# A change to a kernel

A Trainium2 kernel in raw Bass. Each change is traced through the code before it is run; then its result is given, and at the end why.

## The inputs

From the reference program:

~~~python
D_MODEL = 1024
BATCH = 1
SEQ = 256
DEPTH = 2
MIX_WIDTH = D_MODEL
A_HEADS = 8
A_HEAD_DIM = 64
IDX_HEADS = 8
IDX_DIM = 64
TOPK_MAX = 256
Q_BLOCK = 128
B_HEADS = 4
B_KEY_DIM = 64
B_VAL_DIM = 128
GATE_RANK = 16
GATE_TAU = 16.0
CHUNK = 64
D_FF = 2816
N_EXPERTS = 8
TOP_K_EXPERTS = 2
MOE_BLOCK = 256
N_DENSE = (DEPTH + 1) // 2
N_MOE = DEPTH // 2
DN_ALPHA = (2 * DEPTH) ** 0.25
DN_BETA = (8 * DEPTH) ** -0.25
NORM_EPS = 1e-5
A_Q_W = A_HEADS * A_HEAD_DIM
A_K_W = A_HEAD_DIM
A_V_W = A_HEAD_DIM
I_Q_W = IDX_HEADS * IDX_DIM
I_K_W = IDX_DIM
I_W_W = IDX_HEADS
B_Q_W = B_HEADS * B_KEY_DIM
B_K_W = B_HEADS * B_KEY_DIM
B_V_W = B_HEADS * B_VAL_DIM
B_G_W = B_HEADS * B_VAL_DIM
B_A_W = GATE_RANK
SEG_WIDTHS = (A_Q_W, A_K_W, A_V_W, I_Q_W, I_K_W, I_W_W, B_Q_W, B_K_W, B_V_W, B_G_W, B_A_W)
VALUE_SEGS = (2, 8)
PROJ_WIDTH = A_Q_W + A_K_W + A_V_W + I_Q_W + I_K_W + I_W_W + B_Q_W + B_K_W + B_V_W + B_G_W + B_A_W
kernel_name = 'hybrid_dsa_gla_deepnorm_moe'
def setup_inputs(seed: int = 0) -> dict:
    key = jax.random.key(seed)
    ks = jax.random.split(key, 20)
    f32 = jnp.float32
    nrm = lambda k, shape: jax.random.normal(k, shape, f32)
    col_scale = jnp.concatenate([
        jnp.full((w,), DN_BETA if i in VALUE_SEGS else 1.0, f32) for i, w in enumerate(SEG_WIDTHS)])
    return {
        'x': nrm(ks[0], (BATCH, SEQ, D_MODEL)),
        'c': nrm(ks[1], (BATCH, D_MODEL)),
        'w_in': nrm(ks[2], (DEPTH, D_MODEL, PROJ_WIDTH)) * (D_MODEL ** -0.5) * col_scale,
        'w_a2': nrm(ks[3], (DEPTH, GATE_RANK, B_HEADS * B_KEY_DIM)) * (GATE_RANK ** -0.5),
        'b_a': 0.1 * nrm(ks[4], (DEPTH, B_HEADS * B_KEY_DIM)),
        'gla_norm_g': 1.0 + 0.1 * nrm(ks[5], (DEPTH, B_VAL_DIM)),
        'w_out': nrm(ks[6], (DEPTH, MIX_WIDTH, D_MODEL)) * (MIX_WIDTH ** -0.5) * DN_BETA,
        'w_mod': nrm(ks[7], (DEPTH, D_MODEL, 6 * D_MODEL)) * (D_MODEL ** -0.5) * 0.1,
        'b_mod': 0.01 * nrm(ks[8], (DEPTH, 6 * D_MODEL)),
        'ln_g': 1.0 + 0.1 * nrm(ks[9], (DEPTH, 2, D_MODEL)),
        'ln_b': 0.02 * nrm(ks[10], (DEPTH, 2, D_MODEL)),
        'ffn_w_gate': nrm(ks[11], (N_DENSE, D_MODEL, D_FF)) * (D_MODEL ** -0.5),
        'ffn_w_up': nrm(ks[12], (N_DENSE, D_MODEL, D_FF)) * (D_MODEL ** -0.5),
        'ffn_w_down': nrm(ks[13], (N_DENSE, D_FF, D_MODEL)) * (D_FF ** -0.5) * DN_BETA,
        'w_router': nrm(ks[14], (N_MOE, D_MODEL, N_EXPERTS)) * (D_MODEL ** -0.5),
        'b_router': 0.01 * nrm(ks[15], (N_MOE, N_EXPERTS)),
        'moe_w_gate': nrm(ks[16], (N_MOE, N_EXPERTS, D_MODEL, D_FF)) * (D_MODEL ** -0.5),
        'moe_w_up': nrm(ks[17], (N_MOE, N_EXPERTS, D_MODEL, D_FF)) * (D_MODEL ** -0.5),
        'moe_w_down': nrm(ks[18], (N_MOE, N_EXPERTS, D_FF, D_MODEL)) * (D_FF ** -0.5) * DN_BETA,
    }
def setup_inputs(seed=0):
    import zlib
    import numpy as np
    out = dict(_drawn_inputs(seed))
    spreads = {}
    factors = {'b_a': 4.067, 'b_mod': 2.701, 'b_router': 21.744}
    for name, (base, spread) in spreads.items():
        noise = np.random.default_rng([zlib.crc32(name.encode()), seed]).standard_normal(out[name].shape)
        drawn = base * np.exp(spread * noise) if base else spread * noise
        out[name] = __import__('jax').numpy.asarray(drawn.astype(out[name].dtype))
    for name, factor in factors.items():
        out[name] = (out[name] * factor).astype(out[name].dtype)
    return out
~~~

## The kernel

This version passes the check below. Parts that the changes do not touch are left out, as marked.

~~~python
from contextlib import ExitStack
import concourse.bass as bass
from concourse import mybir
F32 = mybir.dt.float32
F32R = mybir.dt.float32r
I32 = mybir.dt.int32
ALU = mybir.AluOpType
ACT = mybir.ActivationFunctionType
AX = mybir.AxisListType
P = 128
D = 1024
KT = D // P
T = 256
TT = T // P
# ... lines 15 to 21 left out
FC = 256
# ... lines 23 to 54 left out
FIRST_MOD = 2
GATES = {2: 0, 9: 1, 10: 2, 11: 3}
MOD_ROWS = [(m + FIRST_MOD, l, a, k) for m, (l, a) in enumerate(MODS) for k in range(KT)]
# ... lines 58 to 63 stand in the diff
ROW_BUF = (YC + YC + YC + HF + YC + HF + HF + [X0 + i for i in range(8)] + HF
           + (HF + YC) * 10
           + YC + HF + YC + HF + HF + [X0 + i for i in range(4)] + HF)
# ... lines 67 to 70 left out
def hybrid_decoder(nc, x, c, w_in, w_a2, b_a, gla_norm_g, w_out, w_mod, b_mod, ln_g, ln_b,
                   ffn_w_gate, ffn_w_up, ffn_w_down, w_router, b_router,
                   moe_w_gate, moe_w_up, moe_w_down, out):
    ctx = ExitStack()
    with ctx:
        top = [16640]
        def place(name, shape, dt=F32, at=None):
            size = 4
            for n in shape[1:]:
                size *= n
            size = (size + 31) // 32 * 32
            if at is None:
                at = top[0]
                top[0] += size
            return nc.alloc_sbuf_tensor_at(name, shape, dt, offset=at)
        def sem(name):
            return ctx.enter_context(nc.semaphore(name))
        x_sb = place("x_sb", [P, TT, D])
        hT_H = place("hT_H", [P, KT, T], F32R)
        hT_L = place("hT_L", [P, KT, T], F32R)
        hfull_at = top[0]
        hfull = place("hfull", [P, KT, T])
        ycat_at = top[0]
        ycat = place("ycat", [P, TT, D])
        rows_at = top[0]
        g_row = place("g_row", [P, D])
        lng_row = place("lng_row", [P, D])
        lnb_row = place("lnb_row", [P, D])
# ... lines 99 to 101 left out
        hid = place("hid", [P, 2, FC])
        silu_g = place("silu_g", [P, 2, FC])
# ... lines 104 to 113 left out
        stage = place("stage", [P, P])
        stage2 = place("stage2", [P, P])
        ln_cols = place("ln_cols", [P, 64])
        cols = place("cols", [P, P])
# ... lines 118 to 123 stand in the diff
        rstd = place("rstd", [P, TT])
        shift_n = place("shift_n", [P, TT])
        iw = place("iw", [P, TT, 8])
# ... lines 127 to 136 left out
        raw_g0 = place("raw_g0", [P, KT, FC])
        raw_u0 = place("raw_u0", [P, KT, FC])
        gu_H0 = place("gu_H0", [P, KT, 2 * FC], F32R)
        gu_L0 = place("gu_L0", [P, KT, 2 * FC], F32R)
        over = top[0]
        raw_g1 = place("raw_g1", [P, KT, FC])
        raw_u1 = place("raw_u1", [P, KT, FC])
        raw_d0 = place("raw_d0", [P, 2, D])
        raw_d1 = place("raw_d1", [P, 2, D])
        d_H = place("d_H", [P, 2, D], F32R)
        d_L = place("d_L", [P, 2, D], F32R)
# ... lines 148 to 153 stand in the diff
        aqT = place("aqT", [P, 4, T])
        iqT = place("iqT", [P, 4, T])
        akP = place("akP", [P, 2, T])
# ... lines 157 to 196 left out
        mod_first = place("mod_first", [P, KT, 2 * D], at=over)
# ... lines 198 to 210 left out
        assert over + 80 * 1024 <= end
# ... lines 212 to 219 left out
        xH0 = place("xH0", [P, D], F32R, at=rows_at)
        xH1 = place("xH1", [P, D], F32R, at=rows_at + 4096)
        xL0 = place("xL0", [P, D], F32R, at=rows_at + 8192)
        xL1 = place("xL1", [P, D], F32R, at=hfull_at + 4096)
        xH, xL = [xH0, xH1], [xL0, xL1]
        XB, XB_ORDER = ((4, 5), (6, 3)), ((0, 0), (1, 0), (1, 1), (0, 1))
        yH = place("yH", [P, D], F32R, at=hfull_at)
        yL = place("yL", [P, D], F32R, at=spare_at + 4096)
        def half(tokens, i):
            return tokens[:, 4 * i:4 * i + 4, :].rearrange("p a b -> p (a b)").rearrange("p (k n) -> p k n", k=KT)
        xgH = [half(hT_H, i) for i in range(2)]
        xgL = [half(hT_L, i) for i in range(2)]
# ... lines 232 to 238 stand in the diff
            f_guH f_guL f_gu f_silu f_hid f_t f_tH f_tL f_dH f_dL f_d
# ... lines 240 to 246 stand in the diff
        m_ld = [sem(f"s_m_ld{i}") for i in range(NRAW)]
        block = ctx.enter_context(nc.Block())
        def step_rows(q):
            n = ROWS_DENSE + sum(ROWS_AT_STEP[:q])
            return range(n, n + ROWS_AT_STEP[q])
        def row_landed(n):
# ... lines 253 to 258 stand in the diff
            return nc.tensor.matmul(out_ap, aL, bH, start=False, stop=last)
        def unit_parts(l, u):
            if u >= NIN:
# ... lines 262 to 277 left out
                total += 16 if n >= 0 and down else 32
            return total
        def slot_width(q):
# ... lines 281 to 290 stand in the diff
                    m, l, a, k = MOD_ROWS[n]
                    mix = int(n >= ROWS_MIX1)
                    before = row_before(n)
                    if before is not None:
                        sp.wait_ge(s["row_rd"], before + 1)
                    if n == 0:
                        sp.wait_ge(s["mod_ps"], 1)
# ... lines 298 to 303 left out
                    if n == ROWS_DENSE:
                        sp.wait_ge(s["hT_L"], 4)
                        sp.wait_ge(s["f_gu"], 2)
                        sp.wait_ge(s["x_ln"], 2)
                    if n == ROWS_MIX1:
                        sp.wait_ge(s["x_ln"], 4)
                    sp.dma_start(mod_row[mix][ROW_BUF[n]][:], w_mod[l, k * P:(k + 1) * P, a * D:(a + 1) * D])\
                        .then_inc(row_ld[ROW_BUF[n]], 16)
            def unit_load(l, u):
                if u >= 4:
                    sp.wait_ge(s["proj"], l * NU + u - 3)
                elif l:
                    if u < 2:
                        sp.wait_ge(s["f_guL"], 2 * (STEPS - 2))
                    elif u == 2:
                        sp.wait_ge(s["f_gu"], 2 * (STEPS - 1))
# ... lines 320 to 331 left out
            def dense_gu(q):
                if q == 0:
                    sp.wait_ge(s["yT_L"], 4)
# ... lines 335 to 347 stand in the diff
            for q in range(STEPS):
                if 1 <= q < STEPS - 1:
                    dense_gu(q + 1)
                if q >= 2:
                    sp.wait_ge(s["f_dL"], 2 * (q - 1))
                sp.dma_start(raw_d[q % 2][:], ffn_w_down[0, q * FC:(q + 1) * FC, :].rearrange("(k p) f -> p k f", p=P))\
                    .then_inc(f_ld["d"][q % 2], 16)
# ... lines 355 to 402 left out
            for t in range(TT):
                sp.wait_ge(s["x_ln"], 7 + t)
                sp.dma_start(out[0, t * P:(t + 1) * P, :], x_sb[:, t, :]).then_inc(s["stored"], 16)
            sp.wait_ge(s["stored"], 16 * TT)
        @block.gpsimd
        def _(pool):
            n = [0]
            def link(ins):
                n[0] += 1
                ins.then_inc(s["pool_chain"], 1)
# ... lines 413 to 419 stand in the diff
            link(pool.memset(ident[:], 0.0))
            link(pool.affine_select(out=ident[:], in_=ident[:], compare_op=ALU.not_equal, fill=1.0, base=0,
# ... lines 422 to 435 left out
            pool.memset(half_neg[:], -0.5).then_inc(s["const"], 1)
            pool.memset(tick[:, 0:1], 0.0).then_inc(s["m_used"], FREE)
            link(pool.memset(stage2[:], 0.0))
            pool.dma_start(stage2[0:32, :], ln_g.rearrange("l s (j p) -> (l s j) p", p=P)).then_inc(s["stage2_ld"], 16)
            pool.dma_start(stage2[32:64, :], ln_b.rearrange("l s (j p) -> (l s j) p", p=P)).then_inc(s["stage2_ld"], 16)
            def load_rows(ph):
                l, k = ph // 2, ph % 2
                pool.dma_start(lng_row[:], ln_g[l, k:k + 1, :].broadcast_to([P, D])).then_inc(s["rows_ld"], 16)
                pool.dma_start(lnb_row[:], ln_b[l, k:k + 1, :].broadcast_to([P, D])).then_inc(s["rows_ld"], 16)
            def norm_power(ph):
                for t in range(TT):
                    pool.wait_ge(s["mv"], ph * TT + t + 1)
                    link(pool.tensor_scalar(veps[:, t:t + 1], mv[:, t, 1:2], EPS, None, ALU.add))
                    link(pool.tensor_tensor(rstd[:, t:t + 1], veps[:, t:t + 1], half_neg[:, 0:1], ALU.pow))
                    pool.tensor_scalar(shift_n[:, t:t + 1], mv[:, t, 0:1], rstd[:, t:t + 1], -1.0, ALU.mult, ALU.mult)\
                        .then_inc(s["rstd"], 1)
            def gate_bias(l, a, row):
                pool.dma_start(row[:], b_mod[l:l + 1, a * D:(a + 1) * D].broadcast_to([P, D])).then_inc(s["brow_ld"], 16)
            def mixer(l):
                link(pool.memset(wa2[:], 0.0))
                pool.dma_start(wa2[0:RANK, :], w_a2[l]).then_inc(s["wa2_ld"], 16)
                pool.memset(baT[:], 0.0).then_inc(s["pads"], 1)
                for part in (qfP, qxP, ikP):
                    pool.memset(part[:], 0.0)
                pool.memset(akP[:], 0.0).then_inc(s["pads"], 1)
                if l:
                    pool.wait_ge(s["x_ln"], 4)
                load_rows(2 * l)
                pool.dma_start(gnorm[:], gla_norm_g[l:l + 1, :].broadcast_to([P, B_DV])).then_inc(s["gn_ld"], 16)
                for t in range(TT):
# ... lines 466 to 473 stand in the diff
            pool.wait_ge(s["x_ln"], 2)
            load_rows(1)
# ... lines 476 to 478 left out
            pool.wait_ge(s["mod_ps"], 10)
            gate_bias(1, 5, gate3_row)
            norm_power(2)
            pool.wait_ge(s["x_ln"], 6)
            pool.wait_ge(s["xsplitL"], 2)
            pool.memset(ycat[:], 0.0).then_inc(s["m_acc"], 4)
# ... lines 485 to 488 left out
        def _(act):
            A = nc.scalar.activation
            n = [0]
            def link(ins):
# ... lines 493 to 500 stand in the diff
                    act.wait_ge(s["proj"], l * NU + u - 2)
                elif l:
                    act.wait_ge(s["f_gu"], 2 * (STEPS - 1))
                dst, src = u_high[(u - PLAIN) % 3], u_raw[u % 4]
                if u in (U_IKW, U_AK):
                    A(dst[:, :, 0:P].rearrange("p k (r c) -> p k r c", r=2),
                      src[:, :, 64:P].unsqueeze(2).broadcast_to([P, KT, 2, 64]), ACT.Copy).then_inc(s["wH"], 1)
                else:
                    A(dst[:], src[:], ACT.Copy).then_inc(s["wH"], 1)
            def evacuate(l, u):
# ... lines 511 to 513 left out
                if u in (U_IQ0, U_IQ1):
                    v = u - U_IQ0
                    last = A(iqT[:, 2 * v:2 * v + 2, :], two, ACT.Copy, scale=SQ)
                elif u in (U_AQ0, U_AQ1):
                    v = u - U_AQ0
                    last = A(aqT[:, 2 * v:2 * v + 2, :], two, ACT.Copy, scale=SQ)
                elif u in (U_IKW, U_AK):
                    act.wait_ge(s["pads"], 2 * l + 2)
# ... lines 522 to 532 left out
                elif u == U_BA:
                    act.wait_ge(s["pads"], 2 * l + 1)
# ... lines 535 to 542 left out
            def high_of_tokens(ph):
                for h in range(2):
                    act.wait_ge(s["hfull"], ph * KT + 4 * h + 4)
                    A(hT_H[:, 4 * h:4 * h + 4, :], hfull[:, 4 * h:4 * h + 4, :], ACT.Copy).then_inc(s["hT_H"], 1)
# ... lines 547 to 575 left out
            def prob_copy(l, g):
                act.wait_ge(s["pt_ps"], l * NG + g + 1)
                dst = pT0[:, 4 * g:4 * g + 4, :] if g < 2 else pT1[:, 4 * (g - 2):4 * (g - 2) + 4, :]
                A(dst, bank[PT_BANK[g]][:].rearrange("p (a b) -> p a b", a=4), ACT.Copy).then_inc(s["pt_sb"], 1)
            def mixer(l):
# ... lines 581 to 604 left out
                A(at_sb[:, 2, :], bank[2][:], ACT.Copy).then_inc(s["at_sb"], 1)
# ... lines 606 to 630 left out
                act.wait_ge(s["row_rd"], 72 if l else 12)
# ... lines 632 to 634 left out
                for i, b in enumerate(YT_BANK):
                    act.wait_ge(s["yT_ps"], 4 * l + i + 1)
                    k = 2 * YT_PAIR[i]
                    A(hT_H[:, k:k + 2, :], bank[b][:].rearrange("p (a t) -> p a t", a=2), ACT.Copy).then_inc(s["yT_H"], 1)
                conv_unit(l, NIN + 3)
            mixer(0)
            def dense_conv_gu(q):
                b = (q + 1) % 2
                if q == 1:
# ... lines 644 to 652 stand in the diff
                if q + 1 < STEPS:
                    dense_conv_gu(q + 1)
                if q < STEPS:
                    act.wait_ge(s["f_gu"], 2 * q + 1)
                    if q >= 1:
                        act.wait_ge(s["f_hid"], 2 * q - 1)
                    A(silu_g[:, 0, :], bank[0][:, 0:FC], ACT.Silu).then_inc(s["f_silu"], 1)
                if q >= 1:
                    act.wait_ge(f_ld["d"][(q - 1) % 2], 16 * ((q - 1) // 2 + 1))
                    for j in range(2):
                        if q >= 2:
                            act.wait_ge(s["f_d"], 4 * (q - 1))
                        A(d_H[:, j, :], raw_d[(q - 1) % 2][:, j, :], ACT.Copy).then_inc(s["f_dH"], 1)
# ... lines 666 to 668 left out
                    A(hidT_H[:, 1], bank[7][:, 0:256].rearrange("p (a t) -> p a t", a=2), ACT.Copy).then_inc(s["f_tH"], 1)
                if q < STEPS:
                    act.wait_ge(s["f_gu"], 2 * q + 2)
                    if q >= 1:
                        act.wait_ge(s["f_hid"], 2 * q)
                    A(silu_g[:, 1, :], bank[1][:, 0:FC], ACT.Silu).then_inc(s["f_silu"], 1)
# ... lines 675 to 677 left out
                    A(hidT_H[:, 0], bank[4][:, 0:256].rearrange("p (a t) -> p a t", a=2), ACT.Copy).then_inc(s["f_tH"], 1)
            mixer(1)
            def high(pr, n, w=WMAX, ends=False):
# ... lines 681 to 684 left out
                A(high_w[g % NHIGH][:, :, 0:w], raw_w[g % NRAW][:, :, 0:w], ACT.Copy).then_inc(s["m_high"], 1)
            def silu_chunk(pr, par, cc):
                E, w = pr * 2 + par, CHUNK_W[cc % 3] // 2
                act.wait_ge(s["m_used"], pr * PER_PAIR + (FIRST + par * PER_EXPERT + GU_AT[cc] + KT if cc else KT) + FREE)
                if not isinstance(E, int) or E or cc:
                    act.wait_ge(s["m_t"], E * 6 + 2 * cc)
                for h in range(2):
                    A(he[:, h * w:(h + 1) * w], bank[h][:, 0:w], ACT.Silu).then_inc(s["m_silu"], 1)
# ... lines 693 to 705 left out
            def expert_rows(E, pr, n):
                act.wait_ge(s["m_used"], pr * PER_PAIR + FIRST + n + FREE)
                for h in range(2):
                    A(yH[:, h * 512:h * 512 + 512], bank[4 + h][:], ACT.Copy).then_inc(s["m_yH"], 1)
            def slots_of_tokens(E):
                act.wait_ge(s["m_st"], E + 1)
                A(one_S[:], bank[7][:, 0:T], ACT.Copy).then_inc(s["m_S"], 1)
# ... lines 713 to 717 left out
            for i, (t, h) in enumerate(XB_ORDER):
                act.wait_ge(s["xb_ps"], i + 1)
                if t:
                    act.wait_ge(s["x_ln"], 6)
                A(xH[t][:, h * 512:(h + 1) * 512], bank[XB[t][h]][:], ACT.Copy).then_inc(s["xsplit"], 1)
            act.wait_ge(s["lg8"], 1)
            A(v2[:, 3, :], v2[:, 2, :], ACT.Exp).then_inc(s["expd"], 1)
            for r in range(4):
# ... lines 726 to 734 stand in the diff
                for q in range(PER_EXPERT):
                    if q == 0:
                        expert_rows(E, pr, par * PER_EXPERT)
                    if q == 2:
                        slots_of_tokens(E)
                    if q == GU_AT[1] + KT:
                        silu_chunk(pr, par, 1)
                    if q == GU_AT[2]:
                        high_hidden(pr, par, 1)
                    if q == GU_AT[2] + KT:
                        silu_chunk(pr, par, 2)
# ... lines 746 to 751 left out
                    if q == GU_AT[3] + KT:
                        silu_chunk(pr, par, 3)
# ... lines 754 to 768 left out
        def _(pe):
            mm = nc.tensor.matmul
            def transposed_tokens(src, signal):
                for b in range(4):
                    for i in range(2):
                        for t in range(TT):
                            kt = 2 * b + i
                            last = nc.tensor.transpose(bank[b][:, i * T + t * P:i * T + (t + 1) * P],
                                                       src[:, t, kt * P:(kt + 1) * P], ident[:])
                    last.then_inc(s[signal], 1)
            def gate_sum(m, banks):
                for h, b in enumerate(banks):
# ... lines 781 to 800 stand in the diff
                    pe.wait_ge(w_ld[u % 4], unit_landed(l, u))
                    w = W_IN_UNITS[u][1]
                    for ct in range((w + P - 1) // P):
                        cc = slice(ct * P, min((ct + 1) * P, w))
                        for kt in range(KT):
                            if u == 0:
                                pe.wait_ge(s["hfull"], 2 * l * KT + kt + 1)
                            last = mm(b[0:min(w, P), ct * T:(ct + 1) * T], u_raw[u % 4][:, kt, cc], hfull[:, kt, :],
# ... lines 809 to 813 left out
                if u == PLAIN:
                    pe.wait_ge(s["hT_L"], 4 * l + 2)
# ... lines 816 to 868 left out
            def mixer(l):
# ... lines 870 to 875 left out
                pe.wait_ge(s["wa2_ld"], 16 * (l + 1))
# ... lines 877 to 941 left out
                for i in range(4):
                    if i % 2 == 0:
                        pe.wait_ge(s["ycat"], 2 * l + 1 + i // 2)
                    mixed_transposes(i)
                pe.wait_ge(s["row_rd"], 72 if l else 8)
# ... lines 947 to 951 left out
                for i in (2, 3):
                    project_out(l, i, range(4, 8))
                    project_out(l, i, range(0, 4))
                    if l == 0:
                        m = i + 1
                        pe.wait_ge(s["row_rd"], (m - 1) * KT)
                        sum_chunk(mod_acc[m % 2], bank[3 * (i - 2)][:, 0:KT]).then_inc(s["mod_ps"], 1)
                    elif i == 2:
                        pe.wait_ge(s["row_rd"], len(MOD_ROWS))
# ... lines 961 to 980 left out
            def gate_up_plain(t):
                for i, (k, raw) in enumerate((("g", raw_g), ("u", raw_u))):
                    pe.wait_ge(f_ld[k][1], 16)
                    for kt in range(KT):
                        if t == 0 and i == 0:
                            pe.wait_ge(s["hfull"], KT + max(kt + 1, 2))
# ... lines 987 to 989 left out
            for q in range(STEPS + 1):
                p = q - 1
                if q == 0:
                    gate_up_plain(0).then_inc(s["f_gu"], 1)
                elif q < STEPS:
                    if q == 1:
                        pe.wait_ge(s["hT_L"], 4)
                    pe.wait_ge(s["f_guL"], 2 * q)
                    pe.wait_ge(s["f_hid"], 2 * p + 1)
                    gate_up(bank[0], lambda k: hT_H[:, k, 0:P], lambda k: hT_L[:, k, 0:P], (q + 1) % 2).then_inc(s["f_gu"], 1)
# ... lines 1000 to 1004 left out
                if q == 0:
                    gate_up_plain(1).then_inc(s["f_gu"], 1)
                elif q < STEPS:
                    gate_up(bank[1], lambda k: hT_H[:, k, P:T], lambda k: hT_L[:, k, P:T], (q + 1) % 2).then_inc(s["f_gu"], 1)
                else:
                    pe.wait_ge(s["row_rd"], ROWS_MIX1)
# ... lines 1011 to 1017 left out
                if q < STEPS:
                    pe.wait_ge(s["f_hid"], 2 * q + 1)
                    if q in MOD_AT_STEP:
                        m = MOD_AT_STEP[q]
                        pe.wait_ge(s["row_rd"], (m - 1) * KT)
                        pe.wait_ge(s["f_tL"], 2 * q)
                        sum_chunk(mod_acc[m % 2], bank[4][:, T:T + KT]).then_inc(s["mod_ps"], 1)
# ... lines 1025 to 1027 left out
            pe.wait_ge(s["modT"], 11)
            transposed_tokens(ycat, "xT_ps")
            pe.wait_ge(s["small_ld"], 32)
            for kt in range(KT):
                pe.wait_ge(s["hfull"], 3 * KT + kt + 1)
# ... lines 1033 to 1157 left out
        def _(dve):
            V = nc.vector
            n = [0]
            def link(ins):
# ... lines 1162 to 1187 stand in the diff
            last.then_inc(s["modT"], 1)
            dve.wait_ge(s["modT"], 1)
            def gate_apply(m, banks, row):
                dve.wait_ge(s["mod_ps"], m)
                dve.wait_ge(s["brow_ld"], 16 * (GATES[m] + 1))
                for h, b in enumerate(banks):
                    cc = slice(h * 512, (h + 1) * 512)
                    last = V.scalar_tensor_tensor(out=row[:, cc], in0=bank[b][:], scalar=1.0, in1=row[:, cc],
                                                  op0=ALU.add, op1=ALU.add)
                last.then_inc(s["modT"], 1)
            def modulate(ph):
                base = 48 * (ph // 2) + 24 * (ph % 2)
                for kt in range(KT):
                    if ph == 0:
                        scale, shift = modT[:, base + 8 + kt:base + 9 + kt], modT[:, base + kt:base + kt + 1]
                    else:
                        scale, shift = ln_mod[:, ph - 1, 0, kt:kt + 1], ln_mod[:, ph - 1, 1, kt:kt + 1]
                    dve.wait_ge(s["xT_ps"], 4 * ph + kt // 2 + 1)
                    V.tensor_scalar(hfull[:, kt, :], bank[kt // 2][:, (kt % 2) * T:(kt % 2 + 1) * T], scale, shift,
                                    ALU.mult, ALU.add).then_inc(s["hfull"], 1)
# ... lines 1208 to 1213 left out
            def low_of_tokens(ph):
                for h in range(2):
                    k = slice(4 * h, 4 * h + 4)
                    dve.wait_ge(s["hT_H"], 2 * ph + h + 1)
                    V.tensor_tensor(hT_L[:, k, :], hfull[:, k, :], hT_H[:, k, :].bitcast(F32), ALU.subtract)\
                        .then_inc(s["hT_L"], 1)
            def condition_rows(rows):
                for n in rows:
                    m, l, a, k = MOD_ROWS[n]
                    row, acc = mod_row[int(n >= ROWS_MIX1)][ROW_BUF[n]], mod_acc[m % 2][:]
                    dve.wait_ge(row_ld[ROW_BUF[n]], row_landed(n))
                    if n:
                        dve.wait_ge(s["row_rd"], n)
                    if k == 0:
                        if m >= 4:
                            dve.wait_ge(s["mod_ps"], m - 2)
# ... lines 1230 to 1233 left out
                    last.then_inc(s["row_rd"], 1)
            def low_unit(l, u):
# ... lines 1236 to 1241 left out
                else:
                    V.tensor_tensor(L[:], src[:], H[:].bitcast(F32), ALU.subtract).then_inc(s["wL"], 1)
            def layer_norm(ph, terms):
                dve.wait_ge(s["modT"], (2, 9, 10, 11)[ph])
                dve.wait_ge(s["rows_ld"], 32 * (ph + 1))
# ... lines 1247 to 1256 left out
                if ph < 3:
                    if ph == 0:
                        dve.wait_ge(s["mod_ps"], 4)
                        conditioning(0, 4, bank[3][:, 0:KT]).then_inc(s["modT"], 1)
                        dve.wait_ge(s["modT"], 4)
# ... lines 1262 to 1267 left out
            def norm_out(ph, ts=range(TT)):
                for t in ts:
                    dve.wait_ge(s["x_n"], TT * ph + t + 1)
                    link(V.tensor_tensor(x_sb[:, t, :], ycat[:, t, :], lng_row[:], ALU.mult))
                    V.tensor_tensor(x_sb[:, t, :], x_sb[:, t, :], lnb_row[:], ALU.add).then_inc(s["x_ln"], 1)
# ... lines 1273 to 1295 left out
            def decay(l):
# ... lines 1297 to 1310 left out
                V.tensor_tensor(dec0[:].rearrange("p a (j b) -> p (a j) b", b=BLK), blocks,
                                mid.broadcast_to([P, 2 * T // BLK, BLK]), ALU.subtract).then_inc(s["decay"], 1)
# ... lines 1313 to 1319 left out
            def decay_products(l):
                dve.wait_ge(s["evac"], l * NIN + U_BK + 1)
                dve.wait_ge(s["pads"], 2 * l + 2)
# ... lines 1323 to 1346 left out
            def masked(l):
                for tb in range(2):
                    dve.wait_ge(s["at_ps"], 3 * l + tb + 1)
                    V.tensor_tensor(at_sb[:, tb, :].rearrange("p (h t) -> p h t", h=4),
                                    bank[6 + tb][:].rearrange("p (h t) -> p h t", h=4),
                                    upper_eq[:].unsqueeze(1).broadcast_to([P, 4, P]), ALU.mult).then_inc(s["at_msk"], 1)
# ... lines 1353 to 1365 left out
            def mixer(l):
# ... lines 1367 to 1371 left out
                if l == 0:
                    dve.wait_ge(s["stageT"], 2)
# ... lines 1374 to 1409 left out
                last.then_inc(s["ycat"], 1)
                low_unit(l, NIN + 1)
                attended(l, 1, 1).then_inc(s["ycat"], 1)
                for i, b in enumerate(YT_BANK):
                    dve.wait_ge(s["yT_H"], 4 * l + i + 1)
                    k = slice(2 * YT_PAIR[i], 2 * YT_PAIR[i] + 2)
                    V.tensor_tensor(hT_L[:, k, :], bank[b][:].rearrange("p (a t) -> p a t", a=2),
                                    hT_H[:, k, :].bitcast(F32), ALU.subtract).then_inc(s["yT_L"], 1)
# ... lines 1418 to 1422 left out
                if l == 0:
                    dve.wait_ge(s["mod_ps"], 3)
                    conditioning(0, 3, bank[0][:, 0:KT]).then_inc(s["modT"], 1)
                else:
                    gate_apply(11, (0, 3), gate3_row)
                def terms(t):
                    for h in range(2):
                        dve.wait_ge(s["proj"], l * NU + NIN + 3 + h)
                        cc = slice(h * 512, (h + 1) * 512)
                        last = V.tensor_tensor(ycat[:, t, cc], bank[4 + 2 * t + h][:], g_row[:, cc], ALU.mult)
                    link(last)
                layer_norm(ph, terms)
# ... lines 1435 to 1444 stand in the diff
                if q + 1 < STEPS:
                    dense_low_gu(q + 1)
                if q < STEPS:
# ... lines 1448 to 1450 left out
                    V.tensor_tensor(hid[:, 0, :], silu_g[:, 0, :], bank[0][:, FC:2 * FC], ALU.mult).then_inc(s["f_hid"], 1)
                if q == 0:
                    norm_out(0)
                if q >= 1:
                    for j in range(2):
                        dve.wait_ge(s["f_dH"], 2 * p + j + 1)
                        V.tensor_tensor(d_L[:, j, :], raw_d[p % 2][:, j, :], d_H[:, j, :].bitcast(F32), ALU.subtract)\
                            .then_inc(s["f_dL"], 1)
                    dve.wait_ge(s["f_tH"], 2 * p + 2)
                    V.tensor_tensor(hidT_L[:, 1], bank[7][:, 0:256].rearrange("p (a t) -> p a t", a=2),
                                    hidT_H[:, 1].bitcast(F32), ALU.subtract).then_inc(s["f_tL"], 1)
                if q == STEPS:
                    gate_apply(9, (0, 1), g_row)
                if q < STEPS:
# ... lines 1465 to 1467 left out
                    V.tensor_tensor(hid[:, 1, :], silu_g[:, 1, :], bank[1][:, FC:2 * FC], ALU.mult).then_inc(s["f_hid"], 1)
                    condition_rows(step_rows(q))
                    dve.wait_ge(s["f_tH"], 2 * q + 1)
                    if q in MOD_AT_STEP:
                        conditioning(*MODS[MOD_AT_STEP[q] - FIRST_MOD], bank[4][:, T:T + KT]).then_inc(s["modT"], 1)
                    V.tensor_tensor(hidT_L[:, 0], bank[4][:, 0:256].rearrange("p (a t) -> p a t", a=2),
                                    hidT_H[:, 0].bitcast(F32), ALU.subtract).then_inc(s["f_tL"], 1)
# ... lines 1475 to 1484 left out
            dve.wait_ge(s["small_ld"], 32)
# ... lines 1486 to 1503 left out
            V.tensor_tensor(sel[:], oh1[:], oh2[:], ALU.add).then_inc(s["sel"], 1)
            V.tensor_tensor(v2[:, 2, :], v2[:, 1, :], v2[:, 0, :], ALU.subtract).then_inc(s["lg8"], 1)
            def low(pr, n, w=WMAX):
                g = FIRST + n
                dve.wait_ge(s["m_high"], pr * PER_PAIR + g + 1)
                V.tensor_tensor(low_w[g % NRAW][:, :, 0:w], raw_w[g % NRAW][:, :, 0:w], high_w[g % NHIGH][:, :, 0:w].bitcast(F32),
                                ALU.subtract).then_inc(s["m_low"], 1)
# ... lines 1511 to 1552 left out
            def hidden_chunk(pr, par, cc):
                E, w = pr * 2 + par, CHUNK_W[cc % 3] // 2
                for h in range(2):
                    dve.wait_ge(s["m_silu"], E * 6 + 2 * cc + h + 1)
                    a = he[:, h * w:(h + 1) * w]
                    V.tensor_tensor(a, a, bank[2 + h][:, 0:w], ALU.mult).then_inc(s["m_hid"], 1)
            def low_hidden(pr, par, cc):
                E, nt = pr * 2 + par, TILES[cc % 3]
                for h in range(2):
                    dve.wait_ge(s["m_tH"], E * 6 + 2 * cc + h + 1)
                    n = min(4, nt - 4 * h)
                    V.tensor_tensor(heT_L[:, 4 * h:4 * h + n, :], bank[6 + h][:, 0:n * P].rearrange("p (a t) -> p a t", a=n),
                                    heT_H[:, 4 * h:4 * h + n, :].bitcast(F32), ALU.subtract).then_inc(s["m_tL"], 1)
            def expert_rows(E):
                for h in range(2):
                    dve.wait_ge(s["m_yH"], E * 2 + (h + 1))
                    cc = slice(h * 512, (h + 1) * 512)
                    V.tensor_tensor(yL[:, cc], bank[4 + h][:], yH[:, cc].bitcast(F32), ALU.subtract).then_inc(s["m_yL"], 1)
            def accumulate(E, quarters, banks):
                for i, b in zip(quarters, banks):
                    t, h = i // 2, i % 2
                    a = ycat[:, t, h * 512:(h + 1) * 512]
                    dve.wait_ge(s["m_sc"], E * 4 + (i + 1))
                    if i == 0:
                        dve.wait_ge(s["m_acc"], E * 4 + 4)
                    V.scalar_tensor_tensor(out=a, in0=bank[b][:], scalar=gate_tab[:, t, bass.ds(E, 1)],
# ... lines 1579 to 1587 stand in the diff
                for q in range(PER_EXPERT):
                    if q == 0:
                        one_hot(E, "m_oS")
# ... lines 1591 to 1594 left out
                    if q == GU_AT[1] + KT:
                        hidden_chunk(pr, par, 1)
# ... lines 1597 to 1602 left out
                    if q == GU_AT[2] + KT:
                        hidden_chunk(pr, par, 2)
# ... lines 1605 to 1650 left out
~~~

## The check

Each version is built for the chip and then run in the instruction-level simulator with its race detector on. The run must end, and the outputs must be finite and agree with the reference within bounds. A version can fail by a data race, a semaphore race, a deadlock, NaN or inf, wrong values, a read of memory that it has not written, or a refusal by the build. The simulator fills memory that was never written with NaN and refuses most reads of bytes that still belong to an earlier tile.

## Change 1, to the kernel above

~~~diff
--- before.py
+++ after.py
@@ -58,6 +58,8 @@
 ROWS_DENSE, ROWS_MIX1 = 24, 64
 ROWS_AT_STEP = (0, 5, 5, 5, 5, 4, 4, 4, 4, 4, 0)
 MOD_AT_STEP = {3: 5, 5: 6, 6: 7, 8: 8}
+FIRST_ROWS = [(1, k) for k in range(4)] + [(a, k + 4 * a) for k in range(4) for a in (1, 0)] + [(0, k) for k in range(4, 8)]
+X_AFTER = (9, 11)
 HF0, HF1, YC0, YC1, X0 = range(5)
 NROWBUF = X0 + 8
 HF, YC = [HF0, HF1], [YC0, YC1]
@@ -118,6 +120,7 @@
         modT = place("modT", [P, DEPTH * 48])
         ln_mod = place("ln_mod", [P, 3, 2, KT], at=stage_at)
         c_act = place("c_act", [P, KT])
+        c_col = place("c_col", [P, KT])
         stats = place("stats", [P, TT, 2, 6])
         mv = place("mv", [P, TT, 2])
         veps = place("veps", [P, TT])
@@ -148,6 +151,7 @@
         gu_H1 = place("gu_H1", [P, KT, 2 * FC], F32R)
         gu_L1 = place("gu_L1", [P, KT, 2 * FC], F32R)
         end = top[0]
+        gu_in1 = nc.alloc_sbuf_tensor_at("gu_in1", [P, KT, 2 * FC], F32, offset=end - KT * 2 * FC * 4)
         raw_g, raw_u, raw_d = [raw_g0, raw_g1], [raw_u0, raw_u1], [raw_d0, raw_d1]
         gu_H, gu_L = [gu_H0, gu_H1], [gu_L0, gu_L1]
         top[0] = over
@@ -232,7 +236,7 @@
         gate3_row = mod_acc[0]
         bank = [ctx.enter_context(nc.psum_tensor(f"bank{i}", [P, 512], F32)) for i in range(8)]
         s = {}
-        for name in """const x_ld stage_ld stage2_ld small_ld rows_ld wa2_ld pads stageT cols_rd cact mod_sum row_rd mod_ps modT x_ln xT_ps hfull hT_H hT_L
+        for name in """const c_ld x_ld stage_ld stage2_ld small_ld rows_ld wa2_ld pads stageT cols_rd cact mod_sum row_rd mod_ps modT x_ln xT_ps hfull hT_H hT_L
             brow_ld gn_ld wH wL proj evac idx_ps relu idxacc dve_chain act_chain pool_chain z_ps az decay
             qe ke kx_e kfac_rd gla_in at_ps at_sb at_msk o_ps ssq rms lg_ps lg_sb nmax pexp pt_ps pt_sb pv_ps ycat
             yT_ps yT_H yT_L mv rstd x_n ln_cols stored
@@ -240,7 +244,7 @@
             rt_ps lg8 expd sel rank_ps npass counts lg_rd xb_ps xsplit xsplitL G xg_ps xg
             m_high m_low m_used m_silu m_hid m_t m_tH m_tL m_oS m_st m_S m_sc m_acc m_yH m_yL m_end""".split():
             s[name] = sem("s_" + name)
-        mod_ld = [sem(f"s_mod_ld{i}") for i in range(KT)]
+        mod_ld = [sem(f"s_mod_ld{i}") for i in range(len(FIRST_ROWS))]
         row_ld = [sem(f"s_row_ld{i}") for i in range(NROWBUF)]
         w_ld = [sem(f"s_w_ld{i}") for i in range(4)]
         f_ld = {k: [sem(f"s_f_ld_{k}{i}") for i in range(2)] for k in "gud"}
@@ -253,6 +257,11 @@
             return 16 * sum(ROW_BUF[i] == ROW_BUF[n] for i in range(n + 1))
         def row_before(n):
             return max((i for i in range(n) if ROW_BUF[i] == ROW_BUF[n]), default=None)
+        def gate_up_in(q):
+            if q == 2:
+                return gu_in1[:, :, 0:FC], gu_in1[:, :, FC:2 * FC]
+            b = (q + 1) % 2
+            return raw_g[b][:], raw_u[b][:]
         def mm3(out_ap, aH, aL, bH, bL, first, last):
             nc.tensor.matmul(out_ap, aH, bH, start=first, stop=False)
             nc.tensor.matmul(out_ap, aH, bL, start=False, stop=False)
@@ -281,10 +290,12 @@
             return CHUNK_W[2] if GU_AT[2] <= q < GU_AT[2] + KT else WMAX
         @block.sync
         def _(sp):
-            for k in range(KT):
-                sp.dma_start(mod_first[:, k, :], w_mod[0, k * P:(k + 1) * P, 0:2 * D]).then_inc(mod_ld[k], 16)
-                if k >= KT - TT:
-                    t = k - (KT - TT)
+            for i, (a, k) in enumerate(FIRST_ROWS):
+                sp.dma_start(mod_first[:, k, a * D:(a + 1) * D], w_mod[0, k * P:(k + 1) * P, a * D:(a + 1) * D]).then_inc(mod_ld[i], 16)
+                if i == 0:
+                    sp.dma_start(c_col[:], c.rearrange("a (j p) -> p (a j)", p=P), allow_slow_non_contiguous=True).then_inc(s["c_ld"], 16)
+                if i in X_AFTER:
+                    t = X_AFTER.index(i)
                     sp.dma_start(x_sb[:, t, :], x[0, t * P:(t + 1) * P, :]).then_inc(s["x_ld"], 16)
             def load_mod_rows(*rows):
                 for n in rows:
@@ -335,13 +346,14 @@
                 elif q == 1:
                     sp.wait_ge(s["proj"], NU)
                 elif q == 2:
-                    sp.wait_ge(s["f_gu"], 2)
+                    sp.wait_ge(s["row_rd"], 22)
                 else:
                     sp.wait_ge(s["f_guL"], 2 * (q - 2))
                 b = (q + 1) % 2
                 f = slice(q * FC, (q + 1) * FC)
-                sp.dma_start(raw_g[b][:], ffn_w_gate[0, :, f].rearrange("(k p) f -> p k f", p=P)).then_inc(f_ld["g"][b], 16)
-                sp.dma_start(raw_u[b][:], ffn_w_up[0, :, f].rearrange("(k p) f -> p k f", p=P)).then_inc(f_ld["u"][b], 16)
+                g_in, u_in = gate_up_in(q)
+                sp.dma_start(g_in, ffn_w_gate[0, :, f].rearrange("(k p) f -> p k f", p=P)).then_inc(f_ld["g"][b], 16)
+                sp.dma_start(u_in, ffn_w_up[0, :, f].rearrange("(k p) f -> p k f", p=P)).then_inc(f_ld["u"][b], 16)
             load_mod_rows(*range(14, ROWS_DENSE))
             dense_gu(0)
             dense_gu(1)
@@ -413,7 +425,6 @@
                 pool.wait_ge(s["pool_chain"], n[0])
             link(pool.memset(stage[:], 0.0))
             pool.dma_start(stage[0:96, :], b_mod.rearrange("l (j p) -> (l j) p", p=P)).then_inc(s["stage_ld"], 16)
-            pool.dma_start(stage[96:104, :], c.rearrange("a (j p) -> (a j) p", p=P)).then_inc(s["stage_ld"], 16)
             pool.dma_start(stage[104:108, :], b_a.rearrange("l (j p) -> (l j) p", p=P)).then_inc(s["stage_ld"], 16)
             pool.dma_start(wr[:], w_router[0].rearrange("(k p) e -> p k e", p=P)).then_inc(s["small_ld"], 16)
             pool.dma_start(br_row[:], b_router[0:1, :].broadcast_to([P, NE])).then_inc(s["small_ld"], 16)
@@ -466,8 +477,8 @@
                     pool.wait_ge(s["ssq"], l * TT + t + 1)
                     link(pool.tensor_scalar(rms[:, t, :], ssq[:, t, :], 1.0 / B_DV, EPS, ALU.mult, ALU.add))
                     pool.tensor_tensor(rms[:, t, :], rms[:, t, :], half_neg[:, 4:8], ALU.pow).then_inc(s["rms"], 1)
+            pool.wait_ge(s["mod_sum"], 2)
             gate_bias(0, 2, g_row)
-            pool.wait_ge(s["mod_sum"], 1)
             mixer(0)
             norm_power(0)
             gate_bias(0, 5, g_row)
@@ -493,8 +504,8 @@
                 n[0] += 1
                 ins.then_inc(s["act_chain"], 1)
                 act.wait_ge(s["act_chain"], n[0])
-            act.wait_ge(s["cols_rd"], 1)
-            A(c_act[:], cols[:, 96:104], ACT.Silu).then_inc(s["cact"], 1)
+            act.wait_ge(s["c_ld"], 16)
+            A(c_act[:], c_col[:], ACT.Silu).then_inc(s["cact"], 1)
             def conv_unit(l, u):
                 act.wait_ge(w_ld[u % 4], unit_landed(l, u))
                 if u >= PLAIN + 3:
@@ -644,9 +655,9 @@
                     act.wait_ge(s["proj"], NU)
                 else:
                     act.wait_ge(s["f_gu"], 2 * (q - 1))
-                for i, (k, raw) in enumerate((("g", raw_g), ("u", raw_u))):
+                for i, k in enumerate("gu"):
                     act.wait_ge(f_ld[k][b], 16 * (q // 2 + 1))
-                    A(gu_H[b][:, :, i * FC:(i + 1) * FC], raw[b][:], ACT.Copy).then_inc(s["f_guH"], 1)
+                    A(gu_H[b][:, :, i * FC:(i + 1) * FC], gate_up_in(q)[i], ACT.Copy).then_inc(s["f_guH"], 1)
             normalise(0)
             high_of_tokens(1)
             for q in range(STEPS + 1):
@@ -726,9 +737,9 @@
                 gathered(0, r, 6 if r % 2 == 0 else 4)
             for k in range(3, 8):
                 high(0, k - FIRST)
-            silu_chunk(0, 0, 0)
             for k in range(3):
                 high(0, k)
+            silu_chunk(0, 0, 0)
             high_hidden(0, 0, 0)
             def act_expert(pr, par, final, ends):
                 E = pr * 2 + par
@@ -781,20 +792,21 @@
                     last = mm(bank[b][:], ones[:, 0:P], mod_acc[m % 2][:, h * 512:(h + 1) * 512], start=True, stop=True)
                 last.then_inc(s["mod_ps"], 1)
             pe.wait_ge(s["const"], 1)
-            pe.wait_ge(s["stage_ld"], 48)
+            pe.wait_ge(s["stage_ld"], 32)
             nc.tensor.transpose(bank[7][:, 0:P], stage[:], ident[:]).then_inc(s["stageT"], 1)
-            pe.wait_ge(s["cact"], 1)
-            pe.wait_ge(s["x_ld"], 32)
-            transposed_tokens(x_sb, "xT_ps")
             def sum_chunk(acc, o):
                 for k in range(KT):
                     last = mm(o[:, k:k + 1], acc[:, k * P:(k + 1) * P], ones[:, 0:1], start=True, stop=True)
                 return last
             pe.wait_ge(s["mod_sum"], 1)
-            sum_chunk(ycat[:, 0, :], bank[6][:, 0:KT])
-            sum_chunk(ycat[:, 1, :], bank[6][:, KT:2 * KT]).then_inc(s["mod_ps"], 1)
+            sum_chunk(ycat[:, 1, :], bank[6][:, KT:2 * KT])
+            pe.wait_ge(s["cols_rd"], 1)
             pe.wait_ge(s["stage2_ld"], 32)
             nc.tensor.transpose(bank[7][:, 0:P], stage2[:], ident[:]).then_inc(s["stageT"], 1)
+            pe.wait_ge(s["x_ld"], 32)
+            transposed_tokens(x_sb, "xT_ps")
+            pe.wait_ge(s["mod_sum"], 2)
+            sum_chunk(ycat[:, 0, :], bank[6][:, 0:KT]).then_inc(s["mod_ps"], 1)
             def project(l, u):
                 b = bank[4 + u % 2]
                 if u < PLAIN:
@@ -1162,26 +1174,31 @@
                 n[0] += 1
                 ins.then_inc(s["dve_chain"], 1)
                 dve.wait_ge(s["dve_chain"], n[0])
-            dve.wait_ge(s["stageT"], 1)
-            V.tensor_copy(cols[:], bank[7][:, 0:P]).then_inc(s["cols_rd"], 1)
-            dve.wait_ge(s["cols_rd"], 1)
             def conditioning(l, a, o):
                 c0 = 48 * l + 8 * a
                 return V.scalar_tensor_tensor(out=modT[:, c0:c0 + 8], in0=o, scalar=0.0 if a % 3 == 0 else 1.0,
                                               in1=cols[:, c0:c0 + 8], op0=ALU.add, op1=ALU.add)
             dve.wait_ge(s["cact"], 1)
-            for k in range(KT):
-                dve.wait_ge(mod_ld[k], 16)
-                for a in range(2):
-                    w, acc = mod_first[:, k, a * D:(a + 1) * D], ycat[:, a, :]
-                    if k == 0:
-                        last = V.tensor_scalar(acc, w, c_act[:, 0:1], None, ALU.mult)
-                    else:
-                        last = V.scalar_tensor_tensor(out=acc, in0=w, scalar=c_act[:, k:k + 1], in1=acc,
-                                                      op0=ALU.mult, op1=ALU.add)
-                if k < KT - 1:
-                    link(last)
-            last.then_inc(s["mod_sum"], 1)
+            before = [0, 0]
+            for i, (a, k) in enumerate(FIRST_ROWS):
+                dve.wait_ge(mod_ld[i], 16)
+                w, acc = mod_first[:, k, a * D:(a + 1) * D], ycat[:, a, :]
+                if k == 0:
+                    last = V.tensor_scalar(acc, w, c_act[:, 0:1], None, ALU.mult)
+                else:
+                    dve.wait_ge(s["dve_chain"], before[a])
+                    last = V.scalar_tensor_tensor(out=acc, in0=w, scalar=c_act[:, k:k + 1], in1=acc,
+                                                  op0=ALU.mult, op1=ALU.add)
+                if k == KT - 1:
+                    last.then_inc(s["mod_sum"], 1)
+                else:
+                    last.then_inc(s["dve_chain"], 1)
+                    n[0] += 1
+                    before[a] = n[0]
+                if i == 8:
+                    dve.wait_ge(s["stageT"], 1)
+                    V.tensor_copy(cols[:], bank[7][:, 0:P]).then_inc(s["cols_rd"], 1)
+            dve.wait_ge(s["cols_rd"], 1)
             dve.wait_ge(s["mod_ps"], 1)
             for a in range(2):
                 last = conditioning(0, a, bank[6][:, a * KT:(a + 1) * KT])
@@ -1435,10 +1452,10 @@
             mixer(0)
             def dense_low_gu(q):
                 b = (q + 1) % 2
-                for i, raw in enumerate((raw_g, raw_u)):
+                for i in range(2):
                     cc = slice(i * FC, (i + 1) * FC)
                     dve.wait_ge(s["f_guH"], 2 * q + i - 1)
-                    V.tensor_tensor(gu_L[b][:, :, cc], raw[b][:], gu_H[b][:, :, cc].bitcast(F32), ALU.subtract)\
+                    V.tensor_tensor(gu_L[b][:, :, cc], gate_up_in(q)[i], gu_H[b][:, :, cc].bitcast(F32), ALU.subtract)\
                         .then_inc(s["f_guL"], 1)
             for q in range(STEPS + 1):
                 p = q - 1
@@ -1579,9 +1596,9 @@
                                            in1=a, op0=ALU.mult, op1=ALU.add).then_inc(s["m_acc"], 1)
             for k in range(3, 8):
                 low(0, k - FIRST)
-            hidden_chunk(0, 0, 0)
             for k in range(3):
                 low(0, k)
+            hidden_chunk(0, 0, 0)
             low_hidden(0, 0, 0)
             def dve_expert(pr, par, final, ends):
                 E = pr * 2 + par
~~~

### Trace

1. Hunks in order.
 - `FIRST_ROWS`, `X_AFTER`: new constants.
 - `c_col`: new [P, 8] tile.
 - `gu_in1`: a fixed F32 tile over the 16384 bytes below `end`.
 - Semaphores: `c_ld` is new, and `mod_ld` goes from 8 to 16.
 - `gate_up_in(q)`: selects the input tile per step.
 - sp start: 16 half-row loads, with `c_col` and `x` among them.
 - `dense_gu`: q == 2 waits `row_rd` 22 instead of `f_gu` 2 and writes `gu_in1`.
 - Pool: the c rows leave `stage`, and `gate_bias(0, 2, g_row)` moves after `mod_sum` 2.
 - ACT: Silu reads `c_col`; the dense conversion reads `gate_up_in(q)`; expert `silu_chunk` moves after three `high`.
 - PE: `stage_ld` 32; prologue order changes over banks 0-3, 6, 7.
 - DVE: prologue loop, `dense_low_gu`, and `hidden_chunk` moves after three `low`.

2. `FIRST_ROWS` by hand: i=0..3 are (1,0)..(1,3). Then come (1,4),(0,0),(1,5),(0,1),(1,6),(0,2),(1,7),(0,3) at i=4..11, and (0,4)..(0,7) at i=12..15. That is 16 distinct pairs, each with its own `mod_ld[i]`. Both x loads are issued, after i=9 and i=11, and PE waits for the full `x_ld` 32. Coverage is complete.

3. DVE accumulation. At i=0, k=0 starts `ycat[:, 1, :]`, and `before[1]`=1. At i=4, `before[1]`=5. At i=5, (0,0) starts the other half, and `before[0]`=6. At i=6, the wait is `dve_chain` 5, the increment of i=4, and DVE is strict FIFO. At i=10, k=7 raises `mod_sum` to 1; at i=15 it becomes 2. Each read-modify-write waits on the previous write of its own half. Closed by `dve.wait_ge(s["dve_chain"], before[a])`.

4. Can the prologue deadlock? DVE at i=8 waits `stageT` 1. PE gives that after `const` and `stage_ld` 32, and two stage DMAs remain (b_mod, b_a), giving 32. PE then waits `mod_sum` 1 (i=10), `cols_rd` (i=8), `stage2_ld`, `x_ld`, `mod_sum` 2. DVE needs nothing more from PE before i=15, so there is no cycle. The second bank 7 transpose follows `pe.wait_ge(s["cols_rd"], 1)`, so the copy out of bank 7 is ordered.

5. Bank 6: `ycat` half 1 goes to columns 8..15, half 0 later to 0..7. Each matmul has start=True; the Trainium skill's PSUM page says such a start clears bits, not data, so the earlier columns survive. `mod_ps` comes from the last matmul, and PE matmuls complete in order. DVE reads after `mod_ps` 1.

6. `c_col[p, j]` is c[128j+p], the same value that the transpose of `stage[96:104]` gave. It is written by one DMA, waited on by `act.wait_ge(s["c_ld"], 16)`, and c_act is read after `cact`. Runs are 4 bytes: 1024 elements, slow but legal by the explicit flag. ACT no longer waits on `cols_rd` itself, but `proj` follows `hfull`, which follows the DVE copy of `cols`.

7. Pool's mixer memsets may lie over `mod_first`. They now wait `mod_sum` 2, the last read of it. Moving the gate_bias load only delays `brow_ld` 16, and nothing in the prologue needs it.

8. `gu_in1` geometry: 8 · 512 · 4 = 16384 bytes, exactly `gu_L1`, the last tile placed before `end`. At q=2, b=1: ACT writes `gu_H[1]` from `gu_in1`, then DVE computes `gu_L[1]` from `gu_in1` at identical element addresses. It is an fp32 `tensor_tensor` with output exactly on input 0, and the two column halves are disjoint. `f_guH` orders ACT's read before the overwrite. At q=4, `gate_up_in` returns to `raw_g1`. The arithmetic is sound.

9. Is the tail free when the q=2 load starts? sp has already passed `yT_L` 4 and `proj` NU for q=0 and q=1. Rows 14..21 use the eight X buffers (6+2+2+2+2=14 rows before them), so `row_rd` 22 covers their last read. The hidden placements cannot be checked, but the wait matches. It cannot starve: `mod_ps` 4, needed by the first layer norm, already requires `row_rd` 24.

10. What else did the removed `f_gu` 2 wait order? Loads of q=0 and q=2 both have b=1, so both increment `f_ld["g"][1]` and `f_ld["u"][1]`. PE's reader of q=0 is `gate_up_plain`: `pe.wait_ge(f_ld[k][1], 16)`, then it reads `raw_g[1]` and `raw_u[1]`. Before, the q=2 DMA was issued only after `f_gu` 2, that is after both `gate_up_plain` calls had passed that wait, so 16 could mean only q=0.
 Now the sp sequence is dense_gu(0), dense_gu(1) (wait `proj` NU), the step 0 raw_d load, then at loop q=1 dense_gu(2) (wait `row_rd` 22). Lines after the raw_d load are left out; `ROWS_AT_STEP[0]` is 0, so `step_rows(0)` names no row to load there.

11. Does `row_rd` 22 or `proj` NU imply that q=0 landed? `row_rd` comes from DVE's condition rows, which wait only on `row_ld`. `proj` NU comes from PE's output projection, before `gate_up_plain`. Neither producer waits on `f_ld`. Does queue order help? The DMA page of the Trainium skill says completion is not FIFO per issuing engine, and that two DMAs in flight on one semaphore can fill each other's count, so one semaphore per in-flight slot is needed. Hence the 16 can be made of q=0 engines plus q=2 engines, with part of `raw_g1` still unwritten. The suspicion stands.

12. ACT's wait at q=2 is 16 · (2//2+1) = 32, the sum of both loads, so that one is exact. The fault is confined to the PE wait of 16, for "g" and "u" alike.

13. MoE order: `high(0, 0..2)` now precedes `silu_chunk`, and `low` likewise precedes `hidden_chunk`. `low` waits only `m_high`. `high`'s waits are left out; with 8 first chunks, n=0..2 is g=8..10, and `silu_chunk` itself needs `m_used` KT + FREE, so three slots released by those eight chunks would suffice. No cycle appears in the printed lines.

14. Weighing: the prologue, the alias and the reorder close. What remains is step 10: the q=2 gate and up loads may be in flight with the q=0 loads on one semaphore, and PE's wait for 16 can be met by either. The detector should name that as a semaphore race before any value goes wrong; the early overwrite of data is avoided because `gu_in1` is a separate tile. A left-out sp line in step 0 that waits for the first loads would be the only escape.

Verdict before the run: it fails with a semaphore race (chance of passing: 20 in 100).

### Result

The version failed with a semaphore race.

~~~text
SemaphoreRace: PE (I-4975) waits for semaphore $237 s_f_ld_g1 >= 16, which can be met by SP (I-317) (incremented it to 16) and also by SP (I-324) (incremented it to 32): on hardware the wait may pass after either.
~~~

## Trying a fix

Steps 10 and 11 found it. Semaphore $237 `s_f_ld_g1` is PE's wait of 16 in `gate_up_plain`; SP (I-317) is the gate load of q=0 and SP (I-324) that of q=2. The up loads on `f_ld["u"][1]` have the same fault.

~~~diff
--- before.py
+++ after.py
@@ -348,4 +348,6 @@
                 elif q == 2:
                     sp.wait_ge(s["row_rd"], 22)
+                    sp.wait_ge(f_ld["g"][1], 16)
+                    sp.wait_ge(f_ld["u"][1], 16)
                 else:
                     sp.wait_ge(s["f_guL"], 2 * (q - 2))
~~~

The q=2 increments now follow the q=0 increments that PE counts, which is enough even when PE has not yet waited. The early load into `gu_in1` stays. The new waits depend only on DMAs already issued, so they add no cycle. The remaining risk is a hidden fault: an unprinted mixer tile under `gu_in1`, or the left-out waits behind the moved `silu_chunk` and `hidden_chunk`. Chance of passing: 87 in 100.

The patched version passed the check.

The pass confirms that SP's two waits of 16 remove the reported race. The patch cures the fault; neither version was run on a chip. It gives up one overlap: the q=2 gate and up loads no longer fly with the q=0 ones, and SP's later loads queue behind the same waits. The q=2 loads still need not wait for `f_gu` 2, and `gu_in1` stays. The up wait was not tested alone. No other printed load needs it: q=4 waits `f_guL` 4.

## Why change 1 failed

The rule: a wait for at least a count is unambiguous when an increment that it did not count is ordered after the wait, or after the increments that it counted. Before the change, `sp.wait_ge(s["f_gu"], 2)` gave the first order, since both `gate_up_plain` calls had then passed their waits. `row_rd` 22 gives neither; SP's waits on `f_ld` give the second.

The fault is also one for a chip (not run): PE may read `raw_g1` or `raw_u1` before it has fully landed.

The trace in hindsight. The verdict before the run was right. Step 10 decided it by asking what the removed `f_gu` 2 had ordered, and step 11 by asking whether `row_rd` 22 replaces it.

One detail in step 11 is false: "wait only on `row_ld`". `condition_rows` also waits `row_rd` n and, at k = 0 with m >= 4, `mod_ps` m - 2. Row 16 (m = 4) therefore waits `mod_ps` 2. The finding stands, as the message shows.

Step 13 assumed the value of `FIRST` and what `high` waits for; both stand in left-out lines. Step 9 could not see the placements. The result settles the doubt in step 14: no left-out SP wait rescues the order. The patched version leaves the prologue, `gu_in1` and the MoE reorder unchanged, and it passes the check.

To carry over. When a DMA load is moved earlier into a buffer of its own, check whether its completion semaphore is still shared with an older load, and whether the removed wait was what kept a reader's count unambiguous.
